# A change to a kernel

A Trainium2 kernel in raw Bass. Each change is traced through the code before it is run; then its result is given, and at the end why.

## The inputs

From the reference program:

~~~python
D_MODEL = 1024
BATCH = 1
SEQ = 512
DEPTH = 2
GRID_W = 64
CTX_LEN = 256
N_EVEN = (DEPTH + 1) // 2
N_ODD = DEPTH // 2
EPS = 1e-6
ML_HEADS = 4
ML_DK = 64
ML_DV = 128
ML_CHUNK = 64
SC_WIDTH = D_MODEL // 2
CONV_K = 3
HYB_SIZES = (ML_HEADS * ML_DK, ML_HEADS * ML_DK, ML_HEADS * ML_DV, ML_HEADS * ML_DV, 4 * ML_HEADS, SC_WIDTH, SC_WIDTH, SC_WIDTH)
HYB_IN = sum(HYB_SIZES)
HYB_OUT = ML_HEADS * ML_DV + SC_WIDTH
ATT_HEADS = 16
KV_HEADS = 4
HEAD_DIM = 64
ATT_IN = (ATT_HEADS + 2 * KV_HEADS) * HEAD_DIM
Q_BLOCK = 128
ROPE_THETA = 10000.0
MLP_HIDDEN = 4 * D_MODEL
D_MIX = D_MODEL
D_POOL = D_MIX // 2
D_SGU = D_MIX // 2
POOL_WINDOWS = (2, 4, 8, 16)
N_POOL_GROUPS = len(POOL_WINDOWS)
POOL_GROUP_DIM = D_POOL // N_POOL_GROUPS
CHUNK = 128
SGU_HEADS = 4
SGU_HEAD_DIM = D_SGU // SGU_HEADS
D_IN = D_POOL + 2 * D_SGU
D_FF = 2816
CONV_WIDTH = 3
N_MOD = 6
DEEPNORM_ALPHA = (2.0 * DEPTH) ** 0.25
DEEPNORM_BETA = (8.0 * DEPTH) ** -0.25
LN_EPS = 1e-5
def setup_inputs(seed=0):
    out = dict(first_inputs(seed))
    for name, value in second_inputs(seed + 1).items():
        if name != "x":
            out[name + "_2"] = value
    return out
def setup_inputs(seed=0):
    import zlib
    import numpy as np
    out = dict(_drawn_inputs(seed))
    spreads = {}
    factors = {'mlstm_norm_g': 4.865, 'q_norm_g': 8.0, 'k_norm_g': 8.0}
    for name, (base, spread) in spreads.items():
        noise = np.random.default_rng([zlib.crc32(name.encode()), seed]).standard_normal(out[name].shape)
        drawn = base * np.exp(spread * noise) if base else spread * noise
        out[name] = __import__('jax').numpy.asarray(drawn.astype(out[name].dtype))
    for name, factor in factors.items():
        out[name] = (out[name] * factor).astype(out[name].dtype)
    return out
~~~

## The kernel

This version passes the check below. Parts that the changes do not touch are left out, as marked.

~~~python
from contextlib import ExitStack
import numpy as np
import concourse.bass as bass
from concourse import mybir
ALU = mybir.AluOpType
ACT = mybir.ActivationFunctionType
AX = mybir.AxisListType
F32 = mybir.dt.float32
F32R = mybir.dt.float32r
P = 128
D = 1024
KD = D // P
NC, NX = 256, 512
# ... lines 14 to 23 left out
EPS, LN_EPS = 1e-6, 1e-5
# ... lines 25 to 40 left out
N_UNITS = T_S + 2 * N_S
ADA = 48
_at = {}
_n = 0
# ... lines 45 to 51 stand in the diff
C_ID, C_ONE, C_BD, C_ROT, C_MF, C_MB, C_TRI, C_RC = [P * i for i in range(8)]
CON_N = 7 * P + 64
class At:
    def __init__(self, c, i=None, s=0):
        self.c, self.i, self.s = c, i, s
    def __add__(self, n):
        return At(self.c + n, self.i, self.s)
    def __mod__(self, n):
        assert self.i is None or self.s % n == 0
        return self.c % n
    def __floordiv__(self, n):
        assert self.i is None or self.s % n == 0
        return At(self.c // n, self.i, self.s // n)
    def times(self, n):
        return At(self.c * n, self.i, self.s * n)
    def value(self):
        return self.c if self.i is None else self.i * self.s + self.c
    def positive(self):
        assert self.i is None or self.c > 0, "a loop's first wait would be for nothing"
        return self.c > 0
def wait(eng, sem, at):
    if not isinstance(at, At):
# ... lines 74 to 80 stand in the diff
            return where.enter_context(nc.sbuf_tensor(name, shape, dt))
        def sem(name):
            return ctx.enter_context(nc.semaphore(name))
        X = sb("X", [P, KD, NT])
        Wraw = sb("Wraw", [P, 4, D])
        Whi = sb("Whi", [P, 2, D], F32R)
        Wlo = sb("Wlo", [P, 2, D], F32R)
        Araw = sb("Araw", [P, 2, D])
        CB = sb("CB", [P, 2, D])
        VEC = sb("VEC", [P, VEC_N])
        CON = sb("CON", [P, CON_N])
        Junk = sb("Junk", [P, D])
        MOD = sb("MOD", [P, 2, 2, ADA])
        MRAW = sb("MRAW", [P, 2, 2, ADA])
        GAIN = sb("GAIN", [P, 2, 2, 2, KD])
        OFFS = sb("OFFS", [P, 2, KD])
        LNA = sb("LNA", [P, 4, KD])
        SQ = sb("SQ", [P, 2, NT])
# ... lines 99 to 105 stand in the diff
        blockones = CON[:, C_BD:C_BD + P]
        rotate = CON[:, C_ROT:C_ROT + P]
        mask_f = CON[:, C_MF:C_MF + P]
        mask_b = CON[:, C_MB:C_MB + P]
        tri = CON[:, C_TRI:C_TRI + P]
# ... lines 111 to 116 stand in the diff
        RM = sb("RM", [P, NT], where=hyb)
        p1 = ExitStack()
        h0 = [sb("h0_hi", [P, KD, NT], F32R, p1), sb("h0_lo", [P, KD, NT], F32R, p1)]
        rows = [sb(f"rows{i}", [P, NT], where=p1) for i in range(3)]
        p1.close()
        pn = ExitStack()
        NUM = [sb("num_f", [P, MH, NT], where=pn), sb("num_b", [P, MH, NT], where=pn)]
        pn.close()
        p2 = ExitStack()
        mixa = [sb("mixa_hi", [P, 4, NT], F32R, p2), sb("mixa_lo", [P, 4, NT], F32R, p2)]
        Mb = sb("Mb", [P, NT], where=p2)
        MD = sb("MD", [P, NT], where=p2)
        DN = sb("DN", [P, NT], where=p2)
        p3 = ExitStack()
        PW = sum(NT - P * i for i in range(TT))
        PB = sb("PB", [P, 2, PW], where=p3)
        p3.close()
        mixb = [sb("mixb_hi", [P, 4, NT], F32R, p2), sb("mixb_lo", [P, 4, NT], F32R, p2)]
        p2.close()
        hyb.close()
# ... lines 137 to 163 left out
        p8 = ExitStack()
        hs = [sb("hs_hi", [P, KD, NX], F32R, p8), sb("hs_lo", [P, KD, NX], F32R, p8)]
        p9 = ExitStack()
        ms = [sb("ms_hi", [P, KD, NX], F32R, p9), sb("ms_lo", [P, KD, NX], F32R, p9)]
        PAD = 16
        PA = sb("PA", [P, SGH, PAD + NX], where=p9)
        PS = sb("PS", [P, 2, PAD + NX], where=p9)
        PO = sb("PO", [P, NX], where=p9)
        UG = sb("UG", [P, SGH, NX], where=p9)
        VT = sb("VT", [P, 4, NX], where=p9)
        SW = sb("SW", [P, SGH, P], where=p9)
        POW = sb("POW", [P, SGH, P], where=p9)
        ROW = sb("ROW", [P, 3, NX], where=p9)
        p9.close()
        hid2 = [sb("hid2_hi", [P, CH, NX], F32R, p8), sb("hid2_lo", [P, CH, NX], F32R, p8)]
        GP = sb("GP", [P, 2, 2 + NX], where=p8)
        CV = sb("CV", [P, 2, NX], where=p8)
        p8.close()
        G = [ctx.enter_context(nc.psum_tensor(f"G{i}", [P, 1024], F32)) for i in range(2)]
        B4 = ctx.enter_context(nc.psum_tensor("B4", [P, 1024], F32))
# ... lines 184 to 191 stand in the diff
        ada_used, silu_done, silu_ready = map(sem, ("ada_used", "silu_done", "silu_ready"))
        cb_free, mods, vlink = map(sem, ("cb_free", "mods", "vlink"))
        src_ready, hid_ready = map(sem, ("src_ready", "hid_ready"))
        sq_ready, acc_used, std_ready, rstd_ready, nt_ready, nhi_ready = map(
            sem, ("sq_ready", "acc_used", "std_ready", "rstd_ready", "nt_ready", "nhi_ready"))
        col_done, spread_done, var_ready, ln_f_ready = map(sem, ("col_done", "spread_done", "var_ready", "ln_f_ready"))
        gate_step, turned, turn_used = map(sem, ("gate_step", "turned", "turn_used"))
        cu_done, acol_ps, acol_ready = map(sem, ("cu_done", "acol_ps", "acol_ready"))
        m_ps, m_used, md_ready, d_ready, sc_done, p_ready, pv_done, num_used = map(
            sem, ("m_ps", "m_used", "md_ready", "d_ready", "sc_done", "p_ready", "pv_done", "num_used"))
        stab_in, stab_ready, den_read, den_ready, den_spread, den_spread_used, hrstd_ready, chi_ready = map(
            sem, ("stab_in", "stab_ready", "den_read", "den_ready", "den_spread", "den_spread_used", "hrstd_ready",
                  "chi_ready"))
        hsum_ready, hsq_ready, hstat_done, hstd_ready, ht_ready, hhi_ready = map(
            sem, ("hsum_ready", "hsq_ready", "hstat_done", "hstd_ready", "ht_ready", "hhi_ready"))
        hsq2_ready, hidhi_ready = map(sem, ("hsq2_ready", "hidhi_ready"))
        qk_sq, qk_stat, qk_std, qk_n, rot_done, qk_ready = map(
            sem, ("qk_sq", "qk_stat", "qk_std", "qk_n", "rot_done", "qk_ready"))
        as_done, amax_ready, aexp_done, aprob_ready, at_done, at_used, apv_done, ao_hi_ready = map(
            sem, ("as_done", "amax_ready", "aexp_done", "aprob_ready", "at_done", "at_used", "apv_done",
                  "ao_hi_ready"))
        ln_hi_ready, ln_x_ready, ln_t_ready = map(sem, ("ln_hi_ready", "ln_x_ready", "ln_t_ready"))
        pooled, pool_done, v_turned, v_turn_used = map(sem, ("pooled", "pool_done", "v_turned", "v_turn_used"))
        v_var, v_std, v_normed, tri_ready, gated_ps, gated_ready, mix_hi = map(
            sem, ("v_var", "v_std", "v_normed", "tri_ready", "gated_ps", "gated_ready", "mix_hi"))
        ffconv0, ffconv, ffgelu, ffhi = map(sem, ("ffconv0", "ffconv", "ffgelu", "ffhi"))
        FULL, LAT = (0, NT), (NC, NT)
# ... lines 219 to 238 left out
        H_M0, H_M1 = 0, 32
        def h_s(l):
            return 64 + NF * l
# ... lines 242 to 251 stand in the diff
                sp.dma_start(Wraw[:, s, :], wstream[bass.ds(t.value(), 1), :, :].rearrange("a p n -> p (a n)")
                             if t.i is not None else wstream[t.c]).then_inc(w_raw[s], 16)
            def stream(a, b):
                n = (b - a) // 4
                if n > 1:
                    with sp.Fori(0, n) as i:
                        for j in range(4):
                            load(At(a + j, i, 4))
                for u in range(a + (4 * n if n > 1 else 0), b):
                    load(At(u))
            for u in range(4):
                load(At(u))
            stream(4, N_HYB + 1)
            sp.wait_ge(gate_step, 14)
            freed(sp, At(21))
            for h in range(MH):
                for d in range(2):
                    sp.dma_start(T[den_row(h, d):den_row(h, d) + 1, h // 2, 0:NT],
                                 RM[64 + 32 * d + h:65 + 32 * d + h, :]).then_inc(stab_in, 16)
            stream(N_HYB + 1, T_ATT + 4)
            sp.wait_ge(src_ready, 8 * S_N2 + 1)
            sp.dma_start(ROPE[:, :, :], rope_d).then_inc(late_in, 16)
            stream(T_ATT + 4, T_S)
            for l in range(2):
                t0 = T_S + l * N_S
                stream(t0, t0 + 4)
                sp.wait_ge(src_ready, 8 * s_set(l, 0) + 8)
                sp.dma_start(POW[:, :, :], poolw_d[l]).then_inc(late_in, 16)
                sp.dma_start(SW[:, :, :], sguw_d[l]).then_inc(late_in, 16)
                sp.dma_start(ROW[:, :, :], rows_d[l]).then_inc(late_in, 16)
                stream(t0 + 4, t0 + N_S)
            for k in range(KD):
                sp.wait_ge(ln_x_ready, 8 * 3 + k + 1)
                sp.dma_start(out[:, k, :], X[:, k, NC:NT]).then_inc(out_dma, 16)
# ... lines 286 to 304 stand in the diff
        @block.tensor
        def _(pe):
            def product(t, src, rng, kt=KD):
# ... lines 308 to 319 left out
            def first_products(t, src, rng, sem, at, kt=KD, between=None):
                lag = 3 if rng == FULL else 4
                for n in range(kt + lag):
                    if between is not None:
                        between(n)
                    for e, k in ((0, n), (1, n - lag)):
# ... lines 326 to 332 left out
                        if e == 0:
                            pe.wait_ge(sem, (at + (k + 1)).value())
# ... lines 335 to 352 left out
            def norm_stats(n, rng, offset=False):
# ... lines 354 to 366 left out
                if offset:
                    for c in blocks:
                        last = pe.matmul(ps(B6, c * P, (c + 1) * P), RCOL[:, 8 + c:9 + c].to_broadcast([P, P]), ident,
                                         start=True, stop=True)
                last.then_inc(spread_done, 1)
            def turn(n, first, count):
                freed(pe, At(5 + n if n < 4 else T_ATT + n - 4))
                wait(pe, turn_used, n)
                for i in range(count):
                    last = pe.transpose(B6[:, i * P:(i + 1) * P], T[:, n % 2, first + i * P:first + (i + 1) * P],
                                        ident)
                last.then_inc(turned, 1)
            def mlp(t0, h, hid, rng, sset, h0_):
                src = tiles(h) if rng == FULL else latent(h)
                hsrc = tiles(hid) if rng == FULL else latent(hid)
                def chunk(i):
                    first_products(At(t0, i, 2 * CH), src, rng, src_ready, At(8 * sset))
                    for j in range(2, CH):
                        product(At(t0 + j, i, 2 * CH), src, rng)
                    first_products(At(t0 + CH, i, 2 * CH), hsrc, rng, hid_ready, At(h0_, i, CH))
                    for m in range(2, KD):
# ... lines 388 to 394 stand in the diff
            for t in range(2, N_HYB):
                product(At(t), src, FULL)
                if 6 <= t < 10:
                    turn(t - 6, 0, TT)
            pe.wait_ge(gate_step, 15)
            for i in range(TT):
                last = pe.transpose(B4[:, i * GW:(i + 1) * GW], rows[1][0:GW, i * P:(i + 1) * P], ident[0:GW, 0:GW])
            last.then_inc(acol_ps, 1)
            def spread_max(q):
# ... lines 404 to 408 left out
                for a, b in parts(FULL):
# ... lines 410 to 501 left out
            def qk_rotate(n):
# ... lines 503 to 506 left out
                pe.matmul(B6[:, 0:NX], rotate, QN[:, n % 2, NC:NT], start=True, stop=True).then_inc(rot_done, 1)
# ... lines 508 to 625 left out
        def _(act):
            def split_hi(t):
                wait(act, w_raw[t % 4], (t // 4 + 1).times(16))
# ... lines 629 to 638 left out
            def deviation(n, rng):
                c0, c1 = rng[0] // P, rng[1] // P
                act.wait_ge(col_done, n + 1)
                act.activation(RCOL[:, c0:c1], B4[:, c0:c1], ACT.Sqrt, scale=1.0 / D,
                               bias=VEC[:, VEC_AT["eps"]:VEC_AT["eps"] + 1]).then_inc(std_ready, 1)
# ... lines 644 to 654 left out
            def mlp(t0, hid, rng, h0_, after):
                a0, b0 = rng
                off = 0 if rng == FULL else NC
# ... lines 658 to 673 left out
                with act.Fori(0, n) as i:
                    chunk(i)
                t0, h0_ = t0 + 16 * n, h0_ + CH * n
# ... lines 677 to 684 stand in the diff
            act.wait_ge(silu_ready, 4)
            split_hi(At(0))
            split_hi(At(1))
            act.wait_ge(x_in, 32)
            for k in range(KD):
                square(0, k, FULL)
            act.wait_ge(mods, 1)
            norm(0, FULL, 0, 0)
            a, b = FULL
            for t in range(N_HYB):
                evac(At(t))
                g = ps(G[t % 2], a, b)
                if t == 0:
                    gb = VEC_AT["gate_b"]
                    act.activation(rows[0][0:GW, :], g[0:GW, :], ACT.Identity,
                                   bias=VEC[0:GW, gb:gb + 1]).then_inc(gate_step, 1)
                    act.activation(rows[1][0:GW, :], g[64:64 + GW, :], ACT.Identity,
                                   bias=VEC[64:64 + GW, gb:gb + 1]).then_inc(tile_free[0], 1)
                    act.wait_ge(tile_free[0], 1)
                    act.activation(rows[2][0:GW, :], rows[1][0:GW, :], ACT.Abs).then_inc(gate_step, 1)
                    act.wait_ge(gate_step, 2)
                    act.activation(rows[2][0:GW, :], rows[2][0:GW, :], ACT.Exp, scale=-1.0).then_inc(gate_step, 1)
                    act.wait_ge(gate_step, 3)
                    act.activation(rows[2][0:GW, :], rows[2][0:GW, :], ACT.Ln, bias=1.0).then_inc(gate_step, 1)
# ... lines 709 to 716 left out
                elif t < 13:
                    act.activation(SO[:, t - 9, :], g, ACT.Sigmoid).then_inc(tile_free[t % 2], 1)
# ... lines 719 to 751 left out
            def numerator(q):
                act.wait_ge(pv_done, q + 1)
                act.activation(NUM[q % 2][:, q // 2, :], ps(B6, 0, NT), ACT.Copy).then_inc(num_used, 1)
            def head_deviation(h):
# ... lines 756 to 758 left out
                act.activation(RS[:, :], ps(B4, 0, NT), ACT.Sqrt, scale=1.0 / DV,
                               bias=VEC[:, VEC_AT["eps"]:VEC_AT["eps"] + 1]).then_inc(hstd_ready, 1)
# ... lines 761 to 787 left out
            for m in range(KD):
                split_hi(At(T_HOUT + m + 2))
                if m:
                    freed(act, At(T_HOUT + m - 1))
                    square(1, m - 1, FULL)
            freed(act, At(T_HOUT + KD - 1))
# ... lines 794 to 800 stand in the diff
            act.wait_ge(silu_ready, 6)
            act.wait_ge(mods, 3)
            norm(2, FULL, 1, 0)
            for t in range(N_ATT):
# ... lines 805 to 811 left out
                else:
                    n = t - 2
                    a, b = FULL if t < 4 else LAT
# ... lines 815 to 822 left out
                    if n >= 1:
# ... lines 824 to 826 left out
                        act.activation(RS[:, a:b], ps(B4, a, b), ACT.Sqrt, scale=1.0 / HD,
                                       bias=VEC[:, VEC_AT["eps"]:VEC_AT["eps"] + 1]).then_inc(qk_std, 1)
            act.wait_ge(qk_stat, 10)
            act.wait_ge(qk_n, 9)
            act.activation(RS[:, NC:NT], ps(B4, NC, NT), ACT.Sqrt, scale=1.0 / HD,
                           bias=VEC[:, VEC_AT["eps"]:VEC_AT["eps"] + 1]).then_inc(qk_std, 1)
# ... lines 833 to 853 left out
            act.activation(ao[0][:, 7, :], B6[:, 512:1024], ACT.Copy).then_inc(ao_hi_ready, 1)
# ... lines 855 to 862 left out
            def enter(k):
                if k == 0:
                    act.wait_ge(mods, 4)
                act.activation(T[:, k % 2, 0:NX], X[:, k, NC:NT], ACT.Identity, scale=GAIN[:, 0, 0, 0, k:k + 1],
                               bias=MOD[:, 0, 0, k:k + 1]).then_inc(ln_f_ready, 1)
                act.activation(hs[0][:, k, :], X[:, k, NC:NT], ACT.Identity, scale=GAIN[:, 0, 0, 0, k:k + 1],
                               bias=MOD[:, 0, 0, k:k + 1]).then_inc(ln_hi_ready, 1)
            mlp(T_MLP1, hid1, LAT, H_M1, enter)
            def layer_norm(n):
                act.wait_ge(var_ready, n + 1)
                act.activation(RCOL[:, 2:6], RCOL[:, 2:6], ACT.Sqrt,
                               bias=VEC[:, VEC_AT["ln_eps"]:VEC_AT["ln_eps"] + 1]).then_inc(std_ready, 1)
# ... lines 875 to 886 left out
            for l in range(2):
                t0 = T_S + l * N_S
                for t in range(N_MIX):
# ... lines 890 to 902 left out
                    if t == 7:
                        act.wait_ge(v_var, l + 1)
                        act.activation(small[:, 24:28], small[:, 16:24].rearrange("p (c s) -> p c s", s=2)[:, :, 1],
                                       ACT.Sqrt, bias=VEC[:, VEC_AT["ln_eps"]:VEC_AT["ln_eps"] + 1]).then_inc(v_std, 1)
                for g in range(SGH):
                    act.wait_ge(pool_done, 4 * l + g + 1)
                    pscale = VEC_AT["pool_scale"] + 4 * l + g
                    act.activation(ms[0][:, g, :], B6[:, 512 * (g % 2):512 * (g % 2) + NX], ACT.Copy,
                                   scale=VEC[:, pscale:pscale + 1]).then_inc(mix_hi, 1)
# ... lines 912 to 923 left out
                def chunk(i, c0, n_up, last=False):
                    for j in range(n_up):
# ... lines 926 to 930 left out
                        wait(act, ffconv, fn.times(2) + 2)
# ... lines 932 to 942 left out
                with act.Fori(0, 2) as i:
# ... lines 944 to 949 left out
        def _(dve):
            links = [0]
            def link(ins):
                links[0] += 1
                ins.then_inc(vlink, 1)
                dve.wait_ge(vlink, links[0])
            def split_lo(t):
                wait(dve, w_hi, t + 1)
                dve.tensor_tensor(Wlo[:, t % 2, :], Wraw[:, t % 4, :], Whi[:, t % 2, :].bitcast(F32),
                                  ALU.subtract).then_inc(w_lo, 1)
# ... lines 960 to 970 stand in the diff
            def vec(name, n=0, w=1):
                return VEC[:, VEC_AT[name] + n:VEC_AT[name] + n + w]
            def add_bias(layer, par, vectors, a, b):
                for v in range(vectors):
                    link(dve.tensor_tensor(MOD[:, par, v, a:b], MRAW[:, par, v, a:b], vec("ada_b", ADA * layer + a, b - a),
                                           ALU.add))
            def gains(layer, par, which, vectors):
                for v in range(vectors):
                    link(dve.scalar_tensor_tensor(out=GAIN[:, par, which, v, :],
                                                  in0=MOD[:, par, v, 24 * which + 8:24 * which + 16], scalar=1.0,
                                                  in1=vec(("norm1_g", "norm2_g")[which], 8 * layer, 8),
                                                  op0=ALU.add, op1=ALU.mult))
            def add_squares(n, k, rng, total=False):
                a, b = rng
                wait(dve, sq_ready, 8 * n + k + 1)
                if k == 0:
                    return
                wait(dve, acc_used, 7 * n + k - 1)
                if total:
                    dve.tensor_tensor(Junk[:, 0:NX], X[:, 0, a:b] if k == 1 else Junk[:, 0:NX], X[:, k, a:b], ALU.add)
                dve.tensor_tensor(RS[:, a:b], RS[:, a:b], SQ[:, k % 2, a:b], ALU.add).then_inc(acc_used, 1)
# ... lines 992 to 1027 left out
            def mlp(t0, hid, rng, h0_, par, ada_layer, ada_par, vectors, before, after):
# ... lines 1029 to 1055 left out
                            after(m - 1)
                        step(CH + m)
                n = HID // P // CH - 1
                with dve.Fori(0, n) as i:
# ... lines 1060 to 1065 stand in the diff
                dve.tensor_tensor(CB[:, v, NT:D], CB[:, v, NT:D], T[:, v, 0:D - NT], ALU.mult).then_inc(silu_ready, 1)
# ... lines 1067 to 1080 stand in the diff
                ins.then_inc(gate_step, 1)
                dve.wait_ge(gate_step, n)
            def flip(dst, src, n):
                dve.tensor_copy(dst[0:32, :], src[0:32, :])
                dve.tensor_copy(dst[32:GW, 0:NC], src[32:GW, 0:NC][:, ::-1])
                step(dve.tensor_copy(dst[32:GW, NC:NT], src[32:GW, NC:NT][:, ::-1]), n)
            def gate_chain(part):
                if part == 0:
# ... lines 1089 to 1092 left out
                    step(dve.tensor_tensor_scan(R[1], ones[0:GW, 0:1].to_broadcast([GW, NT]), R[2], 0.0, ALU.mult,
                                                ALU.add), 7)
# ... lines 1095 to 1097 left out
                if part == 1:
                    step(dve.tensor_tensor(R[1], R[1], R[0], ALU.add), 11)
# ... lines 1100 to 1103 left out
            for t in range(N_HYB):
# ... lines 1105 to 1111 left out
                if 6 <= t < 10:
                    n = t - 6
                    dve.wait_ge(turned, n + 1)
                    dve.tensor_copy(HV[:, :, n * P:(n + 1) * P],
                                    B6[:, 0:NT].rearrange("p (i c) -> p i c", c=P)).then_inc(turn_used, 1)
                if 13 <= t < 21 and t % 2 == 0:
                    j = (t - 13) // 2
                    freed(dve, At(t - 1))
                    if j == 0:
                        dve.wait_ge(turned, 4)
                        link(dve.memset(T[:, 0, :], 0.0))
                    dve.tensor_tensor(T[:, 0, 1:1 + NC], SQ[:, j % 2, 0:NC], ps(g, 0, NC), ALU.mult)
                    link(dve.tensor_tensor(T[:, 0, 3 + NC:3 + NT], SQ[:, j % 2, NC:NT], ps(g, NC, NT), ALU.mult))
# ... lines 1125 to 1127 left out
                    link(dve.tensor_scalar(y, T[:, 0, 0:770], vec("conv_w", j), None, ALU.mult))
                    for k in (1, 2):
                        link(dve.scalar_tensor_tensor(out=y, in0=T[:, 0, k:k + 770], scalar=vec("conv_w", 4 * k + j),
                                                      in1=y, op0=ALU.mult, op1=ALU.add))
                if t >= 21:
                    j = t - 21
                    dve.tensor_tensor(CY[:, j, 1:1 + NC], CY[:, j, 1:1 + NC], ps(g, 0, NC), ALU.mult)
                    link(dve.tensor_tensor(CY[:, j, 3 + NC:3 + NT], CY[:, j, 3 + NC:3 + NT], ps(g, NC, NT), ALU.mult))
                    dve.sem_inc(tile_free[t % 2], 1)
# ... lines 1137 to 1143 stand in the diff
            def mask_max(q):
                dve.wait_ge(m_used, q + 1)
                wait(dve, d_ready, 8 * q)
                mask = (mask_f, mask_b)[q % 2]
                dve.tensor_tensor(MD[:, :].rearrange("p (i t) -> p i t", t=P), Mb[:, :].rearrange("p (i t) -> p i t", t=P),
                                  mask.unsqueeze(1).broadcast_to([P, TT, P]), ALU.add).then_inc(md_ready, 1)
            def denominator(h):
# ... lines 1151 to 1154 left out
                link(dve.tensor_tensor(DN[r, :], G[1][r, NC:NC + NT], T[r, h // 2, 0:NT], ALU.max))
                link(dve.scalar_tensor_tensor(out=DN[r, :], in0=G[1][r, NC:NC + NT], scalar=-1.0, in1=DN[r, :],
# ... lines 1157 to 1163 left out
            def divide(h, d):
# ... lines 1165 to 1168 left out
                if d == 1:
                    dve.wait_ge(den_spread_used, 2 * h + 2)
                    dve.tensor_tensor(y, y, NUM[0][:, h, :], ALU.add).then_inc(hsum_ready, 1)
# ... lines 1172 to 1227 left out
            for m in range(KD):
                add_residual(At(T_HOUT + m), m, FULL, 0, 2)
                if m:
                    add_squares(1, m - 1, FULL)
# ... lines 1232 to 1238 stand in the diff
            gains(1, 1, 1, 2)
            dve.sem_inc(mods, 1)
            dve.wait_ge(silu_done, 6)
            dve.tensor_tensor(CB[:, 0, 0:NT], CB[:, 0, 0:NT], T[:, 0, 0:NT], ALU.mult).then_inc(silu_ready, 1)
            dve.tensor_tensor(CB[:, 0, NT:D], CB[:, 0, NT:D], T[:, 1, 0:D - NT], ALU.mult).then_inc(silu_ready, 1)
            dve.wait_ge(silu_ready, 6)
            norm(2, FULL, 1, 0)
            def qk_finish(n):
                rng = FULL if n < 2 else LAT
                a, b = rng
                dve.wait_ge(qk_std, n + 1)
                link(dve.reciprocal(RS[:, a:b], RS[:, a:b]))
                if n < 2:
                    gain = vec("k_g")
                else:
                    gain = small[:, 0:1]
# ... lines 1255 to 1260 left out
            def qk_turn(n):
# ... lines 1262 to 1265 left out
                dve.tensor_tensor(dst, dst, RT[:, :], ALU.add).then_inc(qk_ready, 1)
            link(dve.tensor_scalar(small[:, 0:1], vec("q_g"), HD ** -0.5, None, ALU.mult))
            for t in range(N_ATT):
                split_lo(At(T_ATT + t + 2))
                if 1 <= t < 3:
                    n = 4 + t - 1
                    dve.wait_ge(turned, n + 1)
                    dve.tensor_copy(AV[:, :, (n - 4) * P:(n - 3) * P],
                                    B6[:, 0:NT].rearrange("p (i c) -> p i c", c=P)).then_inc(turn_used, 1)
# ... lines 1275 to 1302 left out
            add_squares(3, KD - 1, LAT)
            norm(3, LAT, 1, 1)
            def fold(l):
                add_bias(2 + l, l, 1, 0, ADA)
                link(dve.tensor_scalar(GAIN[:, l, 0, 0, :], MOD[:, l, 0, 8:16], 1.0, None, ALU.add))
                link(dve.tensor_scalar(GAIN[:, l, 0, 1, :], MOD[:, l, 0, 32:40], 1.0, None, ALU.add))
            def fold_norm(n, lng, lnb, ln, nxt, which):
                if nxt is not None:
                    scale1, shift = GAIN[:, nxt, 0, which, :], MOD[:, nxt, 0, 24 * which:24 * which + 8]
                    link(dve.tensor_tensor(GAIN[:, n // 2, 1, n % 2, :], scale1, vec(lng, 8 * ln, 8), ALU.mult))
                    link(dve.tensor_tensor(OFFS[:, n % 2, :], scale1, vec(lnb, 8 * ln, 8), ALU.mult))
                    link(dve.tensor_tensor(OFFS[:, n % 2, :], OFFS[:, n % 2, :], shift, ALU.add))
                f = ALPHA if nxt is not None else 1.0
                link(dve.tensor_scalar(LNA[:, 0, :], vec(lng, 8 * ln, 8), f, None, ALU.mult))
                link(dve.tensor_scalar(LNA[:, 1, :], vec(lnb, 8 * ln, 8), f, None, ALU.mult))
            def enter(k):
                dve.wait_ge(ln_f_ready, k + 1)
                dve.wait_ge(ln_hi_ready, k + 1)
                dve.tensor_tensor(hs[1][:, k, :], T[:, k % 2, 0:NX], hs[0][:, k, :].bitcast(F32),
# ... lines 1322 to 1333 stand in the diff
                l = n // 2
                mean, sqs = B4[:, 10:14], B4[:, 2:6]
                dve.wait_ge(col_done, 4 + n + 1)
                link(dve.tensor_scalar(RCOL[:, 10:14], mean, 1.0 / D, None, ALU.mult))
                link(dve.tensor_tensor(RCOL[:, 16:20], RCOL[:, 10:14], RCOL[:, 10:14], ALU.mult))
                link(dve.scalar_tensor_tensor(out=RCOL[:, 2:6], in0=sqs, scalar=1.0 / D, in1=RCOL[:, 16:20], op0=ALU.mult,
# ... lines 1340 to 1342 left out
                link(dve.reciprocal(RCOL[:, 2:6], RCOL[:, 2:6]))
                dve.tensor_tensor(RCOL[:, 10:14], RCOL[:, 10:14], RCOL[:, 2:6], ALU.mult).then_inc(rstd_ready, 1)
                dve.wait_ge(spread_done, 4 + n + 1)
                def scaled(k):
                    wait(dve, ln_x_ready, 8 * n + k - 1)
                    link(dve.tensor_tensor(T[:, k % 2, 0:NX], X[:, k, NC:NT], ps(B4, NC, NT), ALU.mult))
                    dve.tensor_tensor(T[:, k % 2, 0:NX], T[:, k % 2, 0:NX], ps(B6, NC, NT),
# ... lines 1350 to 1359 left out
            for l in range(2):
                t0 = T_S + l * N_S
                for t in range(N_MIX):
# ... lines 1363 to 1371 left out
                    if 1 <= t < 5:
                        n = 4 * l + t - 1
                        dve.wait_ge(v_turned, n + 1)
                        dve.tensor_copy(VT[:, :, (t - 1) * P:t * P],
                                        B6[:, 0:NX].rearrange("p (i c) -> p i c", c=P)).then_inc(v_turn_used, 1)
# ... lines 1377 to 1391 left out
                for g, w in enumerate(POOL_W):
# ... lines 1393 to 1404 left out
                    dve.tensor_tensor(PO[:, 0:16], small[:, 0:16], PA[:, g, PAD:PAD + 16], ALU.subtract).then_inc(pooled, 1)
# ... lines 1406 to 1430 left out
                def chunk(i, c0, n_up, last=False):
# ... lines 1432 to 1436 left out
                    for j in range(n_up):
# ... lines 1438 to 1451 left out
                        dve.tensor_scalar(y, GP[:, j % 2, 2:2 + NX], col(cw + 2 * NF), col(cb), ALU.mult,
                                          ALU.add).then_inc(ffconv0, 1)
                        wait(dve, ffconv0, fn + 1)
                        dve.scalar_tensor_tensor(out=y, in0=GP[:, j % 2, 1:1 + NX], scalar=col(cw + NF), in1=y,
                                                 op0=ALU.mult, op1=ALU.add).then_inc(ffconv, 1)
                        wait(dve, ffconv, fn.times(2) + 1)
                        dve.scalar_tensor_tensor(out=y, in0=GP[:, j % 2, 0:NX], scalar=col(cw), in1=y,
                                                 op0=ALU.mult, op1=ALU.add).then_inc(ffconv, 1)
# ... lines 1460 to 1466 left out
                    for m in range(KD):
# ... lines 1468 to 1471 left out
                        dve.scalar_tensor_tensor(out=X[:, m, NC:NT], in0=ps(G[t % 2], NC, NT),
                                                 scalar=MOD[:, l, 0, 40 + m:41 + m], in1=X[:, m, NC:NT],
                                                 op0=ALU.mult, op1=ALU.add).then_inc(tile_free[t % 2], 1)
                        if last and m:
                            add_squares(5 + 2 * l, m - 1, LAT, total=True)
# ... lines 1477 to 1479 left out
                            more(38 + m + (m == 7), 1 if m < 6 else 2)
                with dve.Fori(0, 2) as i:
                    chunk(i, 0, CH)
# ... lines 1483 to 1489 stand in the diff
                    fold_norm(3, "ln2_g", "ln2_b", 1, None, 0)
                layer_norm(2 * l + 1)
def pack(x):
    f = lambda a: np.ascontiguousarray(np.asarray(a), dtype=np.float32)
    cols = lambda a: f(a).reshape(-1, P).T
    xin = np.concatenate([f(x["ctx"])[0], f(x["x"])[0]], 0)
    xin = f(xin.T.reshape(KD, P, NT).transpose(1, 0, 2))
    def units(w, kt=KD):
        w = f(w)
        if w.shape[0] < KD * P:
            w = np.concatenate([w, np.zeros((KD * P - w.shape[0], w.shape[1]), np.float32)], 0)
        return w.reshape(KD, P, -1, P).transpose(2, 1, 0, 3).reshape(-1, P, KD * P)
    def mlp(w1, w2):
        out = []
        for c in range(HID // D):
            out += [units(w1[:, c * D:(c + 1) * D]), units(w2[c * D:(c + 1) * D])]
        return out
    w = f(x["hyb_w_in"])[0]
    at = np.cumsum([0, 256, 256, 512, 512, 16, 512, 512, 512])
# ... lines 1509 to 1512 left out
    ws = [units(gates), units(q), units(k), units(v), units(o),
          np.stack([units(gc), units(u)], 1).reshape(-1, P, D), units(gb)]
    rows = np.concatenate([np.arange(0, 3 * P), np.arange(4 * P, D), np.arange(3 * P, 4 * P)])
    ws += [units(f(x["hyb_w_out"])[0][rows])]
# ... lines 1517 to 1519 left out
    order = np.concatenate([np.arange(HD * h, HD * (h + 1)) for h in heads])
    ws += [units(w[:, 1280:1536]), units(w[:, 1024:1280]), units(w[:, order]), units(f(x["att_w_out"])[0][order])]
    ws += mlp(f(x["mlp_w1"])[1], f(x["mlp_w2"])[1])
    for l in range(2):
        w = f(x["w_in_2"])[l]
        ws += [units(w[:, 1024:1536]), units(w[:, 0:512]), units(w[:, 512:1024]), units(f(x["w_out_2"])[l])]
        up, down = f(x["w_up_2"])[l], f(x["w_down_2"])[l]
        pairs = np.stack([units(up[:, 0:FF]), units(up[:, FF:])], 1)
        for a, b in ((0, 8), (8, 16), (16, NF)):
            ws += [pairs[a:b].reshape(-1, P, D), units(down[a * P:b * P])]
# ... lines 1530 to 1535 stand in the diff
    for n, c in enumerate((0, 64, 32, 96)):
        gate_b[c:c + 4, 0] = f(x["hyb_gate_b"])[0, 4 * n:4 * n + 4]
    vecs = np.concatenate([
        cols(x["ada_b"]), cols(x["ada_b_2"]), cols(x["norm1_g"]), cols(x["norm2_g"]), gate_b,
# ... lines 1540 to 1552 stand in the diff
    rot = np.zeros((P, P), np.float32)
    for p in range(P):
        if p % 32 < 16:
            rot[p + 16, p] = -1.0
        else:
            rot[p - 16, p] = 1.0
    rc = np.zeros((P, 64), np.float32)
    for g, w in enumerate(POOL_W):
        rc[:, 16 * g:16 * (g + 1)] = 1.0 / np.minimum(np.arange(16) + 1, w)
    late = (i[:, None] > i[None, :]).astype(np.float32)
    return np.concatenate([
        np.eye(P), np.ones((P, P)), (i[:, None] // HD == i[None, :] // HD), rot, BIG * late, BIG * late.T,
        (i[:, None] <= i[None, :]), rc], 1).astype(np.float32)
def rope():
    half = HD // 2
    inv = np.float32(10000.0) ** (-np.arange(0, half, 2, dtype=np.float32) / np.float32(half))
    t = np.arange(NX)
    row, col = (t // GRID_W).astype(np.float32), (t % GRID_W).astype(np.float32)
    ang = np.concatenate([row[:, None] * inv, col[:, None] * inv], -1).astype(np.float32)
    out = np.zeros((P, 2, NX), np.float32)
    for p in range(P):
        f = p % HD
# ... lines 1575 to 1581 stand in the diff
    build(nc, *args, out)
def kernel(**inputs):
    import concourse.bacc as _bacc
# ... lines 1585 to 1587 left out
    arrays = {f"{n}_dram": np.ascontiguousarray(packed[n]) for n in _INS}
    program(nc, arrays)
    r = _run(nc, [arrays], core_ids=[0])
    got = np.asarray(r.results[0]["out_dram"])
    return np.ascontiguousarray(got.transpose(2, 1, 0).reshape(1, NX, D))
~~~

## The check

Each version is built for the chip and then run in the instruction-level simulator with its race detector on. The run must end, and the outputs must be finite and agree with the reference within bounds. A version can fail by a data race, a semaphore race, a deadlock, NaN or inf, wrong values, a read of memory that it has not written, or a refusal by the build. The simulator fills memory that was never written with NaN and refuses most reads of bytes that still belong to an earlier tile.

## Change 1, to the kernel above

~~~diff
--- before.py
+++ after.py
@@ -45,7 +45,7 @@
 for _name, _w in (("ada_b", 4 * ADA), ("norm1_g", 16), ("norm2_g", 16), ("gate_b", 1), ("mnorm_g", 4),
                   ("conv_w", 12), ("q_g", 1), ("k_g", 1), ("pool_scale", 8), ("ln1_g", 16), ("ln1_b", 16),
                   ("ln2_g", 16), ("ln2_b", 16), ("ff_conv_w", 2 * 3 * NF), ("ff_conv_b", 2 * NF),
-                  ("eps", 1), ("ln_eps", 1)):
+                  ("eps", 1), ("ln_eps", 1), ("c", 2 * KD)):
     _at[_name] = _n
     _n += _w
 VEC_AT, VEC_N = dict(_at), _n
@@ -74,7 +74,7 @@
         at = At(at)
     if at.positive():
         eng.wait_ge(sem, at.value())
-def build(nc, xin, cvec, wstream, adaw, vecs_d, consts_d, rope_d, poolw_d, sguw_d, rows_d, out):
+def build(nc, xin, cvec, wstream, adaw, shiftw, vecs_d, consts_d, rope_d, poolw_d, sguw_d, rows_d, out):
     ctx = ExitStack()
     with ctx:
         def sb(name, shape, dt=F32, where=ctx):
@@ -99,7 +99,7 @@
         T = sb("T", [P, 2, PADW])
         RS = sb("RS", [P, NT])
         ACOL = sb("ACOL", [P, TT, GW])
-        small = sb("small", [P, 64])
+        small = sb("small", [P, 56])
         RCOL = small[:, 32:56]
         ident = CON[:, C_ID:C_ID + P]
         ones = CON[:, C_ONE:C_ONE + P]
@@ -111,6 +111,9 @@
         hyb = ExitStack()
         HQ = sb("HQ", [P, 2, NT], where=hyb)
         HK = sb("HK", [P, 2, NT], where=hyb)
+        p0 = ExitStack()
+        SH = sb("SH", [P, KD, D], where=p0)
+        p0.close()
         HV = sb("HV", [P, TT, MH * DV], where=hyb)
         SO = sb("SO", [P, MH, NT], where=hyb)
         CY = sb("CY", [P, 4, 772], where=hyb)
@@ -184,8 +187,11 @@
         B6 = ctx.enter_context(nc.psum_tensor("B6", [P, 1024], F32))
         def ps(bank, a, b):
             return bank[:, NC + a:NC + b]
+        shift_in = [sem(f"shift_in{i}") for i in range(3)]
+        col_sigmoid, col_silu, shift_done = map(sem, ("col_sigmoid", "col_silu", "shift_done"))
         w_raw = [sem(f"w_raw{i}") for i in range(4)]
         ada_raw = [sem(f"ada_raw{i}") for i in range(2)]
+        const_in, c2_in = map(sem, ("const_in", "c2_in"))
         x_in, c_in, small_in, late_in, out_dma = map(sem, ("x_in", "c_in", "small_in", "late_in", "out_dma"))
         w_hi, w_lo, tile_done = map(sem, ("w_hi", "w_lo", "tile_done"))
         tile_free = [sem(f"tile_free{i}") for i in range(2)]
@@ -242,10 +248,15 @@
         block = ctx.enter_context(nc.Block())
         @block.sync
         def _(sp):
+            sp.dma_start(VEC[:, :], vecs_d).then_inc(small_in, 16)
+            for v in range(2):
+                sp.dma_start(CB[:, v, :], cvec[v]).then_inc(c_in, 16)
+            sp.dma_start(SH[:, 0:2, :], shiftw[:, 0:2, :]).then_inc(shift_in[0], 16)
             sp.dma_start(X[:, 0:4, :], xin[:, 0:4, :]).then_inc(x_in, 16)
-            sp.dma_start(VEC[:, :], vecs_d).then_inc(small_in, 16)
-            sp.dma_start(CON[:, :], consts_d).then_inc(small_in, 16)
+            sp.dma_start(SH[:, 2:5, :], shiftw[:, 2:5, :]).then_inc(shift_in[1], 16)
+            sp.dma_start(CON[:, :], consts_d).then_inc(const_in, 16)
             sp.dma_start(X[:, 4:8, :], xin[:, 4:8, :]).then_inc(x_in, 16)
+            sp.dma_start(SH[:, 5:8, :], shiftw[:, 5:8, :]).then_inc(shift_in[2], 16)
             def load(t):
                 wait(sp, w_lo, t + -3)
                 s = t % 4
@@ -286,19 +297,17 @@
             sp.wait_ge(out_dma, 16 * KD)
         @block.gpsimd
         def _(pool):
-            pool.dma_start(CB[:, 0, :], cvec[0]).then_inc(c_in, 16)
-            pool.dma_start(CB[:, 1, :], cvec[1]).then_inc(c_in, 16)
             def load(n):
-                wait(pool, ada_used, n + -1)
+                wait(pool, ada_used, n + -(KD + 1))
                 pool.dma_start(Araw[:, n % 2, :], adaw[bass.ds(n.value(), 1), :, :].rearrange("a p n -> p (a n)")
                                if n.i is not None else adaw[n.c]).then_inc(ada_raw[n % 2], 16)
             for n in range(2):
-                load(At(n))
-            with pool.Fori(0, (2 * ADA - 2) // 2) as i:
+                load(At(KD + n))
+            with pool.Fori(0, (2 * ADA - KD - 2) // 2) as i:
                 for j in range(2):
-                    load(At(2 + j, i, 2))
+                    load(At(KD + 2 + j, i, 2))
             pool.wait_ge(cb_free, 1)
-            pool.dma_start(CB[:, 0, :], cvec[2]).then_inc(c_in, 16)
+            pool.dma_start(CB[:, 0, :], cvec[2]).then_inc(c2_in, 16)
             with pool.Fori(0, ADA) as i:
                 for j in range(2):
                     load(At(2 * ADA + j, i, 2))
@@ -388,7 +397,15 @@
                         product(At(t0 + CH + m, i, 2 * CH), hsrc, rng)
                 with pe.Fori(0, HID // P // CH) as i:
                     chunk(i)
-            pe.wait_ge(small_in, 32)
+            pe.wait_ge(col_silu, 1)
+            for n in range(KD):
+                if n in (0, 2, 5):
+                    pe.wait_ge(shift_in[(0, 2, 5).index(n)], 16)
+                for k in range(KD):
+                    last = pe.matmul(B6[:, 2 * n:2 * n + 2], SH[:, n, k * P:(k + 1) * P], small[:, 2 * k:2 * k + 2],
+                                     start=(k == 0), stop=(k == KD - 1))
+            last.then_inc(shift_done, 1)
+            pe.wait_ge(const_in, 16)
             norm_stats(0, FULL)
             src = tiles(h0)
             first_products(At(0), src, FULL, src_ready, At(8 * S_N0))
@@ -677,8 +694,10 @@
                 chunk(None)
                 freed(act, At(t0 + 2 * CH - 1))
                 after(KD - 1)
+            act.wait_ge(small_in, 16)
+            act.activation(small[:, 16:16 + 2 * KD], VEC[:, VEC_AT["c"]:VEC_AT["c"] + 2 * KD],
+                           ACT.Sigmoid).then_inc(col_sigmoid, 1)
             act.wait_ge(c_in, 32)
-            act.wait_ge(small_in, 32)
             for v in range(2):
                 act.activation(SQ[:, v, 0:NT], CB[:, v, 0:NT], ACT.Sigmoid).then_inc(silu_done, 1)
                 act.activation(T[:, v, 0:D - NT], CB[:, v, NT:D], ACT.Sigmoid).then_inc(silu_done, 1)
@@ -794,7 +813,7 @@
             square(1, KD - 1, FULL)
             norm(1, FULL, 0, 1)
             mlp(T_MLP0, hid0, FULL, H_M0, lambda k: square(2, k, FULL))
-            act.wait_ge(c_in, 48)
+            act.wait_ge(c2_in, 16)
             act.wait_ge(hid_ready, 32)
             act.activation(T[:, 0, 0:NT], CB[:, 0, 0:NT], ACT.Sigmoid).then_inc(silu_done, 1)
             act.activation(T[:, 1, 0:D - NT], CB[:, 0, NT:D], ACT.Sigmoid).then_inc(silu_done, 1)
@@ -960,11 +979,11 @@
             def evac(t):
                 split_lo(t + 2)
             def ada(n, col, par, vectors):
-                wait(dve, ada_raw[n % 2], (n // 2 + 1).times(16))
+                wait(dve, ada_raw[n % 2], (n // 2 + (1 - KD // 2)).times(16))
                 for v in range(vectors):
                     o = MRAW[:, par, v, col.c:col.c + 1] if col.i is None else MRAW[:, par, v, bass.ds(col.value(), 1)]
                     if v + 1 < vectors:
-                        wait(dve, ada_used, n)
+                        wait(dve, ada_used, n + -KD)
                     last = dve.scalar_tensor_tensor(out=Araw[:, n % 2, :] if v + 1 == vectors else Junk[:, :], in0=Araw[:, n % 2, :], scalar=1.0, in1=CB[:, v, :],
                                                     op0=ALU.mult, op1=ALU.mult, accum_out=o)
                 last.then_inc(ada_used, 1)
@@ -1060,6 +1079,9 @@
                     chunk(i, 0)
                 chunk(None, n)
                 after(KD - 1)
+            dve.wait_ge(col_sigmoid, 1)
+            dve.tensor_tensor(small[:, 0:2 * KD], small[:, 16:16 + 2 * KD], vec("c", 0, 2 * KD),
+                              ALU.mult).then_inc(col_silu, 1)
             for v in range(2):
                 dve.wait_ge(silu_done, 2 * v + 2)
                 dve.tensor_tensor(CB[:, v, 0:NT], CB[:, v, 0:NT], SQ[:, v, 0:NT], ALU.mult).then_inc(silu_ready, 1)
@@ -1067,14 +1089,16 @@
             dve.wait_ge(silu_ready, 4)
             split_lo(At(0))
             split_lo(At(1))
-            for n in range(16):
+            for n in range(KD, 2 * KD):
                 ada(At(n), At(n), 0, 2)
-            dve.wait_ge(ada_used, 16)
-            add_bias(0, 0, 2, 0, 16)
+                add_squares(0, n - KD, FULL)
+            dve.wait_ge(ada_used, KD)
+            add_bias(0, 0, 2, KD, 2 * KD)
             gains(0, 0, 0, 2)
+            dve.wait_ge(shift_done, 1)
+            for v in range(2):
+                link(dve.tensor_tensor(MOD[:, 0, v, 0:KD], B6[:, v:v + 2 * KD:2], vec("ada_b", 0, KD), ALU.add))
             dve.sem_inc(mods, 1)
-            for k in range(KD):
-                add_squares(0, k, FULL)
             norm(0, FULL, 0, 0)
             R = [r[0:GW, :] for r in rows]
             def step(ins, n):
@@ -1137,7 +1161,7 @@
                 if t < 16:
                     for n in (16 + 2 * t, 17 + 2 * t):
                         ada(At(n), At(n), 0, 2)
-            dve.wait_ge(ada_used, ADA)
+            dve.wait_ge(ada_used, ADA - KD)
             add_bias(0, 0, 2, 16, ADA)
             gains(0, 0, 1, 2)
             dve.sem_inc(mods, 1)
@@ -1232,7 +1256,7 @@
             add_squares(1, KD - 1, FULL)
             norm(1, FULL, 0, 1)
             mlp(T_MLP0, hid0, FULL, H_M0, 0, 1, 1, 2, lambda: None, lambda k: add_squares(2, k, FULL))
-            dve.wait_ge(ada_used, 2 * ADA)
+            dve.wait_ge(ada_used, 2 * ADA - KD)
             dve.sem_inc(cb_free, 1)
             add_bias(1, 1, 2, 0, ADA)
             gains(1, 1, 0, 2)
@@ -1322,12 +1346,12 @@
                                   ALU.subtract).then_inc(src_ready, 1)
                 dve.tensor_scalar(X[:, k, NC:NT], X[:, k, NC:NT], ALPHA, None, ALU.mult)
             def enter_mods():
-                dve.wait_ge(ada_used, 2 * ADA + 16)
+                dve.wait_ge(ada_used, 2 * ADA + 16 - KD)
                 add_bias(2, 0, 1, 0, 16)
                 link(dve.tensor_scalar(GAIN[:, 0, 0, 0, :], MOD[:, 0, 0, 8:16], 1.0, None, ALU.add))
                 dve.sem_inc(mods, 1)
             mlp(T_MLP1, hid1, LAT, H_M1, 1, 2, 0, 1, enter_mods, enter)
-            dve.wait_ge(ada_used, 3 * ADA)
+            dve.wait_ge(ada_used, 3 * ADA - KD)
             add_bias(2, 0, 1, 16, ADA)
             link(dve.tensor_scalar(GAIN[:, 0, 0, 1, :], MOD[:, 0, 0, 32:40], 1.0, None, ALU.add))
             def layer_norm(n):
@@ -1483,7 +1507,7 @@
                 chunk(None, 2, NF - 2 * CH, last=True)
                 add_squares(5 + 2 * l, KD - 1, LAT, total=True)
                 if l == 0:
-                    dve.wait_ge(ada_used, 4 * ADA)
+                    dve.wait_ge(ada_used, 4 * ADA - KD)
                     fold(1)
                     fold_norm(1, "ln2_g", "ln2_b", 0, 1, 0)
                 else:
@@ -1530,6 +1554,7 @@
     wstream = np.concatenate(ws, 0)
     assert wstream.shape[0] == N_UNITS
     adaw = np.concatenate([f(x["ada_w"]), f(x["ada_w_2"])], 0).transpose(0, 2, 1).reshape(4 * ADA, P, D)
+    shiftw = f(units(f(x["ada_w"])[0][:, 0:D]).transpose(1, 0, 2))
     rep = lambda a: np.broadcast_to(f(a), (P,) + np.shape(a))
     cvec = f(np.stack([rep(x["c"][0]), rep(x["c_ctx"]), rep(x["c_2"][0])], 0))
     gate_b = np.zeros((P, 1), np.float32)
@@ -1540,13 +1565,14 @@
         cols(x["mlstm_norm_g"]), cols(x["conv_w"]), cols(np.concatenate([f(x["q_norm_g"])[0]] * 2)),
         cols(np.concatenate([f(x["k_norm_g"])[0]] * 2)), cols(x["pool_scale_2"]), cols(x["ln1_g_2"]),
         cols(x["ln1_b_2"]), cols(x["ln2_g_2"]), cols(x["ln2_b_2"]), cols(x["conv_w_2"]), cols(x["conv_b_2"]),
-        np.full((P, 1), EPS, np.float32), np.full((P, 1), LN_EPS, np.float32)], 1)
+        np.full((P, 1), EPS, np.float32), np.full((P, 1), LN_EPS, np.float32),
+        np.stack([cols(x["c"]), cols(x["c_ctx"])], 2).reshape(P, 2 * KD)], 1)
     assert vecs.shape[1] == VEC_N
     poolw = f(x["pool_w_2"]).transpose(0, 2, 1, 3)
     sguw = f(x["sgu_w_2"]).transpose(0, 3, 1, 2)
     rows = np.stack([f(x["sgu_ln_g_2"]), f(x["sgu_ln_b_2"]), f(x["sgu_b_2"]).reshape(2, -1)], 1)
     rows = np.broadcast_to(rows[:, None], (2, P, 3, NX))
-    return dict(xin=xin, cvec=cvec, wstream=wstream, adaw=adaw, vecs=vecs, consts=constants(), rope=rope(),
+    return dict(xin=xin, cvec=cvec, wstream=wstream, adaw=adaw, shiftw=shiftw, vecs=vecs, consts=constants(), rope=rope(),
                 poolw=poolw, sguw=sguw, rows=rows)
 def constants():
     i = np.arange(P)
@@ -1575,7 +1601,7 @@
         c = (f // half) * (half // 2) + f % (half // 2)
         out[p, 0], out[p, 1] = np.cos(ang[:, c]), np.sin(ang[:, c])
     return out
-_INS = ["xin", "cvec", "wstream", "adaw", "vecs", "consts", "rope", "poolw", "sguw", "rows"]
+_INS = ["xin", "cvec", "wstream", "adaw", "shiftw", "vecs", "consts", "rope", "poolw", "sguw", "rows"]
 def program(nc, arrays):
     args = [nc.dram_tensor(f"{n}_dram", arrays[f"{n}_dram"].shape, F32, kind="ExternalInput").ap() for n in _INS]
     out = nc.dram_tensor("out_dram", (P, KD, NX), F32, kind="ExternalOutput").ap()
~~~

### Trace

1. The diff, hunk by hunk.
- `VEC_AT`: adds "c", 16 columns at the end.
- `build`: gains `shiftw`.
- `small`: 64 to 56 columns.
- `SH` [P,8,1024] is opened in `p0` after `HK` and closed before `HV`.
- Eight new semaphores.
- SP: VEC, both CB loads, three SH loads, two X loads and CON, with CON now on `const_in`.
- Pool: adaw loads start at unit 8, and cvec[2] goes to `c2_in`.
- PE: 64 matmuls into B6[:, 0:16].
- ACT: a sigmoid into small[:, 16:32], and a `c2_in` wait.
- DVE: `ada` counts shifted by 8, column silu, prologue over units 8..15 with `add_squares` inside, MOD[0:8] from B6, and every `ada_used` total less 8.
- Host: `shiftw`, the "c" columns, `_INS`.

2. Space. With NX=512 and NC=256, NT=768 and TT=6. VEC was 192+32+1+4+12+2+8+64+132+44+2 = 493 columns and is now 509: 1972 to 2036 bytes. `small` goes from 256 to 224. At 32-byte granularity the net growth is 64-32 = 32 bytes.
Fixed part: X 24576, Wraw 16384, Whi, Wlo, Araw and CB 32768, VEC 2048, CON 3840, Junk 4096, MOD and MRAW 1536, GAIN, OFFS and LNA 448, SQ 6144, T 6176 if PADW is 772, RS 3072, ACOL 864 if GW is 36, small 224. This gives 102176.
Hybrid part: HQ and HK 12288, HV 12288, SO 12288, CY 12352, RM 3072, then h0 and rows 49152+9216. This gives 110656.
The total is 212832 against about 208 KiB, so next to nothing remains. PADW, GW and the attention stack are in omitted lines, so this is an estimate, not a closure; it shows no overflow.

3. Does `SH` overlap live data? It is 32768 bytes beginning where HV begins. HV+SO+CY is 36928, so SH ends inside CY, before RM, h0 and rows. HV is first written by DVE after `turned` 1, SO by ACT at t=9, and CY by DVE from t=13. All are downstream of PE tiles that follow the SH matmuls in PE order, and DVE itself waits `shift_done`. No printed line writes these earlier. The alias is ordered.

4. Does `small` lose anything? RCOL is 32:56, and its highest printed index, 16:20, is column 52. Columns 56:64 have no printed user. Columns 0:16 hold the silu and 16:32 the sigmoid; later users (`small[:, 0:1]`, `16:24`) come long after `shift_done`. Fine.

5. SP counts. `small_in` is now 16 from VEC alone. ACT waits 16 and then reads VEC "c". CB's two DMAs make `c_in` 32, and ACT waits 32. X still makes `x_in` 32. Each SH piece has its own semaphore, and PE waits 16 on it at n=0, 2, 5, matching slices 0:2, 2:5, 5:8. None of these waits relies on a partial count of DMAs sharing a semaphore.

6. Who reads CON without a wait now? ACT no longer waits for it. PE waits `const_in` 16 before `norm_stats`. DVE's printed CON readers (`ones` in `gate_chain`, the masks) follow tiles that PE made after that wait. DVE reads `vec(...)` only after `col_sigmoid`, which ACT raised after `small_in`. The ordering carries through.

7. The PE product. The host layout is units[n,p,k*P+c] = w[k*P+p, n*P+c], transposed to [p,n,...]. `SH[:, n, k*P:(k+1)*P]` is thus K=128 by M=128, and the moving operand is small[:, 2k:2k+2], i.e. c and c_ctx for input k*P+p: `np.stack([...], 2).reshape(P, 2*KD)` puts k outside and v inside. The output B6[:, 2n:2n+2] is output column n*P+p, the layout adaw units had.
All eight groups share a bank. Could a later start spoil an earlier one? Per the Trainium skill's PSUM page, the first matmul's flag clears bits over the bank, not data, and group n is complete after k=7 before n+1 starts. The values survive. Both operands are fp32 in SBUF.

8. The B6 read. DVE waits `shift_done` 1, then reads `B6[:, v:v+2*KD:2]`: v=0 gives 0,2..14; v=1 gives 1,3..15. That is eight each against ada_b 0:8. There is one PSUM input, and the output is MOD in SBUF. The next printed PE write of B6 is `turn(0)` at t=6, behind `src_ready`, which DVE raises in `norm` after this read. `norm_stats(0, FULL)` writes B6 only with `offset`, in the printed lines. No bank conflict appears.

9. Pool and `ada` by hand. Units 8 and 9: waits at -1 and 0 are skipped. Loop of 43 trips: i=0 loads 10 and 11 with waits 1 and 2; i=20 loads 50 and 51, waits 41 and 42; i=42 loads 94 and 95, waits 85 and 86. Slot reuse of n-2 needs `ada_used` n-9, exactly that. The second loop begins at 96 with wait 87.
DVE: n=8 waits ada_raw[0] at (4-3)*16 = 16; n=9 ada_raw[1] at 16; n=10 at 32; n=95 at 44*16, the 44th load of that slot. The Junk wait n-8 equals all earlier calls. Constants c remain positive in loops.
Totals: 8, 40, 88, 104, 136, 184 against the calls each must cover: all agree.

10. CB reload. `cb_free` follows `ada_used` 88, i.e. unit 95 done. Pool then writes CB[:, 0], ACT waits `c2_in` 16, the only increment there. It was 48 on a shared count before; this closes.

11. Prologue order on DVE. `add_squares(0, k)` runs k=0..7 after units 8..15. ACT's first squares need `silu_ready` 4, already given by DVE, plus `x_in` and weight units 0 and 1, whose SP loads need no `w_lo`. Without `total`, as called here, `add_squares` touches RS and SQ, while `ada` touches Junk, Araw, MRAW. SQ as silu scratch is read before `silu_ready` 4 is reached. PE meets its SH matmuls before `norm_stats`, needing only `col_silu` and SP DMAs, so DVE's `shift_done` wait cannot form a cycle.

12. Modulation content. `add_bias(0,0,2,8,16)` reads MRAW 8:16, all written; `gains` reads MOD 8:16. MOD 0:8 comes from B6, and the next bias starts at 16. MRAW 0:8 of par 0 is first read for layer 2, after units 96..103 write it. No unwritten column is read before `mods` 1.

13. Weighing. No fault was found. The riskiest new access is the SH load over HV, SO and CY, closed by `last.then_inc(shift_done, 1)` with PE order ahead of the tiles. The residual doubt is the tight SBUF total with omitted sizes, and any omitted wait on `small_in` or `ada_used`. The forecast is that the version passes.

Verdict before the run: it passes the check (chance of passing: 84 in 100).

### Result

The version passed the check.

## Why change 1 passed

A near version failed with a semaphore race:

~~~text
SemaphoreRace: Activation (I-9422) waits for semaphore $114 small_in >= 16, which can be met by SP (I-52) (incremented it to 16) and also by SP (I-58) (incremented it to 32): on hardware the wait may pass after either.
~~~

From that version to this one:

~~~diff
--- before.py
+++ after.py
@@ -192,4 +192,5 @@
         w_raw = [sem(f"w_raw{i}") for i in range(4)]
         ada_raw = [sem(f"ada_raw{i}") for i in range(2)]
+        const_in, c2_in = map(sem, ("const_in", "c2_in"))
         x_in, c_in, small_in, late_in, out_dma = map(sem, ("x_in", "c_in", "small_in", "late_in", "out_dma"))
         w_hi, w_lo, tile_done = map(sem, ("w_hi", "w_lo", "tile_done"))
@@ -254,5 +255,5 @@
             sp.dma_start(X[:, 0:4, :], xin[:, 0:4, :]).then_inc(x_in, 16)
             sp.dma_start(SH[:, 2:5, :], shiftw[:, 2:5, :]).then_inc(shift_in[1], 16)
-            sp.dma_start(CON[:, :], consts_d).then_inc(small_in, 16)
+            sp.dma_start(CON[:, :], consts_d).then_inc(const_in, 16)
             sp.dma_start(X[:, 4:8, :], xin[:, 4:8, :]).then_inc(x_in, 16)
             sp.dma_start(SH[:, 5:8, :], shiftw[:, 5:8, :]).then_inc(shift_in[2], 16)
@@ -307,5 +308,5 @@
                     load(At(KD + 2 + j, i, 2))
             pool.wait_ge(cb_free, 1)
-            pool.dma_start(CB[:, 0, :], cvec[2]).then_inc(c_in, 16)
+            pool.dma_start(CB[:, 0, :], cvec[2]).then_inc(c2_in, 16)
             with pool.Fori(0, ADA) as i:
                 for j in range(2):
@@ -405,5 +406,5 @@
                                      start=(k == 0), stop=(k == KD - 1))
             last.then_inc(shift_done, 1)
-            pe.wait_ge(small_in, 32)
+            pe.wait_ge(const_in, 16)
             norm_stats(0, FULL)
             src = tiles(h0)
@@ -813,5 +814,5 @@
             norm(1, FULL, 0, 1)
             mlp(T_MLP0, hid0, FULL, H_M0, lambda k: square(2, k, FULL))
-            act.wait_ge(c_in, 48)
+            act.wait_ge(c2_in, 16)
             act.wait_ge(hid_ready, 32)
             act.activation(T[:, 0, 0:NT], CB[:, 0, 0:NT], ACT.Sigmoid).then_inc(silu_done, 1)
~~~

The easiest break is the new early wait on ACT. `act.wait_ge(small_in, 16)` guards the sigmoid that reads the "c" columns of `VEC`, so 16 must mean that VEC has landed.

In the near version `sp.dma_start(CON[:, :], consts_d).then_inc(small_in, 16)` fed the same count. The message reports that Activation's wait for 16 can be met by SP I-52 or by SP I-58. The message does not name the buffers, but the VEC and CON loads are the only printed increments of `small_in` in that version, and CON is issued six DMAs after VEC, as I-58 follows I-52. If some of CON's early engine increments helped to fill the count of 16, ACT could read `VEC` before all of its data landed.

The rule behind the message is that an increment which a wait does not count must be ordered after that wait or after the increments it counts; CON's is ordered after neither. The Trainium skill's DMA page agrees: DMAs on one queue do not complete in order, and two in flight on one semaphore can fill each other's count.

Here CON increments `const_in` and PE waits `pe.wait_ge(const_in, 16)`, so VEC is the only increment of `small_in`. The old kernel was protected because it waited only for the total, 32. `c_in` is likewise waited at its full 32. The third vector moved to `c2_in`; on `c_in` it could not have met ACT's wait for 32: its load follows `cb_free`, which comes after that wait.

On a chip. No chip run of this version is shown, and a pass in the simulator leaves that open.

The trace in hindsight. The forecast was right. Step 5 decided it: `small_in` is 16 from VEC alone, and `c_in` is waited at its total.

Two small slips change nothing. Step 3 says "CY by DVE from t=13", but the printed branch needs `t % 2 == 0`, so its first trip is t=14. Step 4 says "16:20, is column 52"; RCOL starts at 32, so those are columns 48 to 51 of `small`.

Step 2 assumed PADW and GW. Step 5 leaves out `late_in` and `stab_in`, whose waits are not printed. Step 9's totals past 40 rest on `ada` calls in left-out lines. The pass settles space, these waits and the counts for the checker.

To carry over. When a change adds an earlier wait for one of several DMAs that share a semaphore, check that no other DMA in flight can supply that count. Waiting for the full total, or one semaphore per separately awaited load, keeps the wait unambiguous.
